# A change to a kernel

A Trainium2 kernel in raw Bass. Each change is traced through the code before it is run; then its result is given, and at the end why.

## The inputs

From the reference program:

~~~python
D_MODEL = 1024
BATCH = 1
SEQ = 1024
DEPTH = 2
DEC_BATCH = 8
DEC_SEQ = 4
PAST_LEN = 4096
PAGE_SIZE = 128
N_HEADS = 8
NOPE_DIM = 64
ROPE_DIM = 32
V_DIM = 64
Q_LORA = 256
KV_LORA = 128
MLA_WIDTH = N_HEADS * V_DIM
GM_GROUPS = 8
GM_HEAD_DIM = 64
GM_WIDTH = GM_GROUPS * GM_HEAD_DIM
CHUNK = 128
IN_WIDTH = Q_LORA + KV_LORA + ROPE_DIM + 2 * GM_WIDTH
D_FF = 4 * D_MODEL
ROPE_THETA = 10000.0
EPS = 1e-6
Q_BLOCK = 128
ATTN_SCALE = (NOPE_DIM + ROPE_DIM) ** -0.5
NEG_INF = -1e30
kernel_name = "hybrid_mla_chunk_gmlp_decode_step"
_drawn_inputs = setup_inputs
def setup_inputs(seed: int = 0) -> dict:
    key = jax.random.key(seed)
    ks = jax.random.split(key, 24)
    n_pages = PAST_LEN // PAGE_SIZE
    n_phys = (DEC_BATCH * n_pages * 5) // 4
    f32 = jnp.float32
    def nrm(k, shape, scale=1.0):
        return jax.random.normal(k, shape, f32) * scale
    def gain(k, shape):
        return 1.0 + 0.1 * jax.random.normal(k, shape, f32)
    page_table = jax.random.permutation(ks[4], n_phys)[:DEC_BATCH * n_pages]
    page_table = page_table.reshape(DEC_BATCH, n_pages).astype(jnp.int32)
    return {
        "x_prompt": nrm(ks[0], (BATCH, SEQ, D_MODEL)),
        "x_sample": nrm(ks[1], (DEC_BATCH, DEC_SEQ, D_MODEL)),
        "cache_kv_latent": nrm(ks[2], (DEPTH, n_phys, PAGE_SIZE, KV_LORA)),
        "cache_k_rope": nrm(ks[3], (DEPTH, n_phys, PAGE_SIZE, ROPE_DIM)),
        "page_table": page_table,
        "norm_mix_pre": gain(ks[5], (DEPTH, D_MODEL)),
        "norm_mix_post": gain(ks[6], (DEPTH, D_MODEL)),
        "w_in": nrm(ks[7], (DEPTH, D_MODEL, IN_WIDTH), D_MODEL ** -0.5),
        "q_norm": gain(ks[8], (DEPTH, Q_LORA)),
        "w_uq": nrm(ks[9], (DEPTH, Q_LORA, N_HEADS, NOPE_DIM + ROPE_DIM), Q_LORA ** -0.5),
        "kv_norm": gain(ks[10], (DEPTH, KV_LORA)),
        "w_uk": nrm(ks[11], (DEPTH, KV_LORA, N_HEADS, NOPE_DIM), KV_LORA ** -0.5),
        "w_uv": nrm(ks[12], (DEPTH, KV_LORA, N_HEADS, V_DIM), KV_LORA ** -0.5),
        "v_norm": gain(ks[13], (DEPTH, GM_WIDTH)),
        "w_spatial": nrm(ks[14], (DEPTH, GM_GROUPS, CHUNK, CHUNK), CHUNK ** -0.5),
        "b_spatial": gain(ks[15], (DEPTH, GM_GROUPS, CHUNK)),
        "w_out": nrm(ks[16], (DEPTH, MLA_WIDTH + GM_WIDTH, D_MODEL), (MLA_WIDTH + GM_WIDTH) ** -0.5),
        "norm_ffn_pre": gain(ks[17], (DEPTH, D_MODEL)),
        "norm_ffn_post": gain(ks[18], (DEPTH, D_MODEL)),
        "w_ff_up": nrm(ks[19], (DEPTH, D_MODEL, D_FF), D_MODEL ** -0.5),
        "w_ff_down": nrm(ks[20], (DEPTH, D_FF, D_MODEL), D_FF ** -0.5),
    }
def setup_inputs(seed=0):
    import zlib
    import numpy as np
    out = dict(_drawn_inputs(seed))
    spreads = {}
    factors = {'cache_k_rope': 4.425, 'q_norm': 5.904}
    for name, (base, spread) in spreads.items():
        noise = np.random.default_rng([zlib.crc32(name.encode()), seed]).standard_normal(out[name].shape)
        drawn = base * np.exp(spread * noise) if base else spread * noise
        out[name] = __import__('jax').numpy.asarray(drawn.astype(out[name].dtype))
    for name, factor in factors.items():
        out[name] = (out[name] * factor).astype(out[name].dtype)
    return out
~~~

## The kernel

This version passes the check below. Parts that the changes do not touch are left out, as marked.

~~~python
from contextlib import ExitStack
import numpy as np
import concourse.bass as bass
from concourse import mybir
F32 = mybir.dt.float32
F32R = mybir.dt.float32r
I32 = mybir.dt.int32
ALU = mybir.AluOpType
ACT = mybir.ActivationFunctionType
AX = mybir.AxisListType
P = 128
D = 1024
# ... lines 13 to 17 left out
TOK = SEQ + NS
NG, GW = 3, TOK // 3
NB = SEQ // P
# ... lines 21 to 26 left out
PAST, PAGE = 4096, 128
# ... lines 28 to 45 left out
UNITS_LAYER = UNITS_IN + UNITS_OUT + UNITS_UP + UNITS_DOWN
# ... lines 47 to 61 left out
C_TRIG, C_ID, C_TRI, C_TRIL, C_NEW, C_WD = 0, TOK, TOK + P, TOK + 2 * P, TOK + 3 * P, TOK + 3 * P + 2 * NS
C_ROW = C_WD + NS
C_ALL = C_ROW + 1
QUADS, QB = DB // 4, 4
CHUNKS = PAST // 512
STEPS = QUADS * CHUNKS
CBUFS = 3
PAIRS = HEADS // 2
KQ = NOPE + ROPE
# ... lines 71 to 100 stand in the diff
        table.append((key, eng, done[eng]))
    return table, {row[0]: n for n, row in enumerate(table)}
RING, RING_AT = ring_table()
RING_ACT = sum(row[1] == "act" for row in RING)
RING_DVE = len(RING) - RING_ACT
class Count:
    def __init__(self, sem, per_layer, credit=0):
        self.sem, self.per, self.credit = sem, per_layer, credit
class Pos:
    def __init__(self, layer, ahead={}):
        self.layer, self.k, self.base, self.ahead = layer, dict(ahead), [], ahead
    def value(self, s, more=0):
        v = self.layer * s.per + (s.credit + self.k.get(s, 0) + more)
        for i, steps in self.base:
            if s in steps:
                v = v + i * steps[s]
        return v
    def whole(self, s, n):
        return self.layer * s.per + (s.credit + n)
    def step(self, s, n=1):
        self.k[s] = self.k.get(s, 0) + n
    def enter(self, i, steps):
        self.base.append((i, steps))
        self.at = dict(self.k)
# ... lines 125 to 133 left out
def build(nc, xT, wst, gains, pre, wuq, wuk, wuv, wsp, bsp, cache_c, cache_k, pages, consts,
          yT, o_cp, o_kp, o_cs, o_ks, o_vs, x_spill):
    with ExitStack() as ctx:
# ... lines 137 to 179 left out
        stat = sb("stat", [P, 64])
# ... lines 181 to 184 left out
        ident = cst[:, C_ID - TOK:C_ID - TOK + P]
# ... lines 186 to 217 left out
        oacc = [zf[:, 9856:9984], cnf[:, 1024:1152]]
        olat = [cnf[:, 1152:1280], zf[:, 0:128]]
# ... lines 220 to 231 left out
        S = {}
# ... lines 233 to 242 left out
        acc_free = count("acc_free", UNITS_LAYER, 4)
# ... lines 244 to 269 left out
        outs = count("outs", 16 * 4)
# ... lines 271 to 288 left out
        gate_l = count("gate_l", NB + 1)
# ... lines 290 to 304 left out
        exped = count("exped", HALVES)
        p_new = count("p_new", HALVES)
        t_full = count("t_full", len(RING))
        t_act = count("t_act", RING_ACT)
# ... lines 309 to 315 left out
        ds_full = count("ds_full", STEPS + QUADS)
# ... lines 317 to 321 left out
        on_new = count("on_new", QUADS)
# ... lines 323 to 384 left out
        def ring_bank(key):
            return ps[4 + RING_AT[key] % 2]
# ... lines 387 to 653 left out
        def _(pool):
# ... lines 655 to 659 left out
            for l in range(DEPTH):
# ... lines 661 to 769 left out
                pool.wait_ge(gate_l.sem, at.value(gate_l, NB + 1))
# ... lines 771 to 776 left out
                pool.wait_ge(t_full.sem, at.value(t_full, len(RING)))
# ... lines 778 to 829 left out
        def _(act):
# ... lines 831 to 868 left out
            def high_h(ks, gain):
                for k in ks:
                    act.wait_ge(x_new.sem, at.value(x_new, k + 1 - KD))
                    act.activation(hh[:, k, :], x[:, k, :], ACT.Copy, scale=gain[:, k:k + 1]).then_inc(hh_new.sem, 1)
# ... lines 873 to 885 left out
            def high_w(s, raw_value, free_value):
                act.wait_ge(raw_in[s].sem, raw_value)
                act.wait_ge(wfree.sem, free_value)
                act.activation(wh[:, s, :], raw[:, s, :], ACT.Copy).then_inc(w_hi.sem, 1)
# ... lines 890 to 894 left out
            def first_high(ks):
                for k in ks:
                    act.activation(hh[:, k, :], x[:, k, :], ACT.Copy, scale=gpre[:, k:k + 1]).then_inc(hh_new.sem, 1)
# ... lines 898 to 907 left out
            act.activation(trir[:, :], tri, ACT.Copy).then_inc(s_rnd, 1)
            for l in range(DEPTH):
# ... lines 910 to 914 left out
                for first, n in ((Z_Q, 2), (Z_C, 1), (Z_V, 4)):
                    act.wait_ge(acc_free.sem, at.value(acc_free, first + n - 2))
# ... lines 917 to 921 left out
                    if first == Z_C:
                        act.wait_ge(qz_new.sem, at.value(qz_new, 1))
                        act.activation(qh, z[:, Z_Q:Z_Q + 2, :], ACT.Copy).then_inc(qh_new.sem, 1)
                    roots(n * P, rin2)
                def take_v(t):
# ... lines 927 to 930 left out
                    act.activation(vn[0:m, t % 2, :], ps[6][0:m, :], ACT.Copy).then_inc(vt_free.sem, 1)
                def take_q(t):
                    act.wait_ge(q_full.sem, at.value(q_full, t + 1))
                    act.activation(groups(qs[0][0:NOPE, t, :]), acc(t)[0:NOPE], ACT.Copy).then_inc(q_act.sem, 1)
                def gate_high(t):
                    act.wait_ge(gated.sem, at.value(gated, t + 1))
                    act.activation(hh[:, 4:8, tok(t)], z[:, Z_U:Z_U + 4, tok(t)], ACT.Copy).then_inc(gate_h.sem, 1)
                def take_vals(kb):
                    act.wait_ge(v_full.sem, at.value(v_full, kb + 1))
                    act.activation(vals[:, kb, :], val_bank(kb), ACT.Copy).then_inc(v_act.sem, 1)
                def take_cn(n):
                    act.wait_ge(ct_full.sem, at.value(ct_full, n + 1))
                    src = ps[6 if n == 1 else 7][:, 0:480].rearrange("p (t n) -> p t n", t=3)
                    if n < 2:
                        act.activation(cn[:, 3 * n:3 * n + 3, :], src, ACT.Copy).then_inc(ct_free.sem, 1)
                    else:
                        act.activation(cn[:, 6:8, :], src[:, 0:2], ACT.Copy)
                        act.activation(cn[0:NS, 8, :], src[0:NS, 2], ACT.Copy).then_inc(ct_free.sem, 1)
                act.wait_ge(wkc_full.sem, at.value(wkc_full, 1))
                act.activation(wkc, ps[7][:, :], ACT.Copy).then_inc(wkc_new.sem, 1)
# ... lines 951 to 962 left out
                def take_key(u, h):
                    act.wait_ge(k_full.sem, at.value(k_full, 2 * u + h + 1))
                    act.activation(keys[0:NOPE, 2 * u, 512 * h:512 * h + 512], key_bank(u, h)[0:NOPE, :],
                                   ACT.Copy).then_inc(k_act.sem, 1)
                def turned(key):
                    n = RING_AT[key]
                    assert RING[n][1] == "act"
                    act.wait_ge(t_full.sem, at.value(t_full, n + 1))
                def exps(i):
                    j, e = JOBS[i // 2][1], i % 2
                    act.wait_ge(nmax.sem, at.value(nmax, i + 1))
                    act.activation(probs[e][:, 0:(j + 1) * P], s_of(e, j), ACT.Exp, bias=stat[:, 32 + e:33 + e],
                                   accum_out=stat[:, 36 + e:37 + e]).then_inc(exped.sem, 1)
                def take_o(k):
                    u, j = JOBS[k]
                    act.wait_ge(o_full.sem, at.value(o_full, k + 1))
                    if k % 2 == 0:
                        act.wait_ge(do_full.sem, at.value(do_full, out_of_step(k // 2) - 1))
                    act.activation(hh[:, u, tok(j)], prompt_o, ACT.Copy).then_inc(o_hi.sem, 1)
                def take_pt(i):
                    n = min(4, JOBS[i // 2][1] + 1)
                    turned(("p", i, 0))
                    act.activation(pts[2 * (i % 2)][:, 0:n, :],
                                   ring_bank(("p", i, 0))[:, 0:n * P].rearrange("p (k n) -> p k n", k=n),
                                   ACT.Copy).then_inc(t_act.sem, 1)
                def take_keys(c, b):
                    turned(("d", c, b))
                    act.activation(ctt[b], ring_bank(("d", c, b)), ACT.Copy).then_inc(t_act.sem, 1)
                def new_exp(quad):
                    act.wait_ge(dmax.sem, at.value(dmax, quad * (CHUNKS + 1) + 1))
                    act.activation(pd[:, 0:NS], ps[7][:, 0:NS], ACT.Exp, bias=stat[:, 10:11],
                                   accum_out=stat[:, 14:15]).then_inc(dexp.sem, 1)
                def new_pt(quad):
                    turned(("n", quad))
                    act.activation(ptn, ring_bank(("n", quad))[0:NS, 0:P], ACT.Copy).then_inc(t_act.sem, 1)
                def step_exp(c):
                    s = (c % CHUNKS + 1) % 2
                    act.wait_ge(dmax.sem, at.value(dmax, c + c // CHUNKS + 2))
                    act.activation(pd, ps[7][:, :], ACT.Exp, bias=stat[:, 10 + s:11 + s],
                                   accum_out=stat[:, 14 + s:15 + s]).then_inc(dexp.sem, 1)
                    act.activation(stat[:, 12 + s:13 + s], stat[:, 10 + (1 - s):11 + (1 - s)], ACT.Exp,
                                   bias=stat[:, 10 + s:11 + s], scale=-1.0).then_inc(dscale.sem, 1)
                def step_pt(c):
                    turned(("x", c))
                    act.activation(ptd, ring_bank(("x", c)).rearrange("p (r n) -> p r n", r=4),
                                   ACT.Copy).then_inc(t_act.sem, 1)
                def more_keys(u):
                    turned(("k", u, 0))
                    bank = ring_bank(("k", u, 0))
                    act.activation(keys[0:NOPE, 2 * (u % 2), 0:512], bank[0:NOPE, :], ACT.Copy)
                    act.activation(keys[0:NOPE, 2 * (u % 2) + 1, 0:512], bank[NOPE:P, :], ACT.Copy).then_inc(t_act.sem, 1)
                gate_high(NB)
                act.wait_ge(qa_full.sem, at.value(qa_full, 1))
                act.activation(qd.rearrange("p (x h t) -> p h x t", x=DB, h=HEADS),
                               ps[6][:, 0:256].rearrange("p (h x t) -> p h x t", h=HEADS, x=DB),
                               ACT.Copy).then_inc(qa_new.sem, 1)
# ... lines 1019 to 1021 left out
                take_vals(0)
                take_vals(2)
                take_cn(0)
                take_cn(1)
                take_vals(4)
                exps(0)
                exps(1)
                take_key(1, 0)
# ... lines 1030 to 1064 stand in the diff
                act.wait_ge(uv_full.sem, at.value(uv_full, 1))
                act.activation(hh[:, 0:4, SEQ:TOK], ps[6][:, 0:P].rearrange("p (u n) -> p u n", u=4),
                               ACT.Copy).then_inc(uv_hi.sem, 1)
                at.step(acc_full, UNITS_IN - 2)
                for m in range(UNITS_OUT - 2):
                    if m == UNITS_OUT - 3:
                        high_w(1, at.whole(raw_in[1], raw_of(1) - 16), at.whole(wfree, T_OUT - 2 + KD - 2))
                    at.step(acc_full)
# ... lines 1073 to 1081 left out
                    act.activation(groups(z[:, m, :]), acc(m), ACT.Copy,
                                   scale=gn[:, G_MIX_POST + m:G_MIX_POST + m + 1]).then_inc(acc_free.sem, 1)
                def take_last(g):
# ... lines 1085 to 1091 left out
                    for u in range(2):
                        ins = act.activation(z[:, 6 + u, cols(g)], two_banks(g)[:, u, :], ACT.Copy,
# ... lines 1094 to 1096 left out
                    else:
                        ins.then_inc(acc_free.sem, 2)
# ... lines 1099 to 1107 left out
                def scaled(k):
                    return act.activation(z[:, k, :], x[:, k, :], ACT.Copy, scale=gn[:, G_FFN_PRE + k:G_FFN_PRE + k + 1])
# ... lines 1110 to 1118 left out
                def high_hid(t, ks, src):
                    act.activation(hid_of(t, hidh)[:, ks, :], src[:, ks, :], ACT.Copy).then_inc(hid_h.sem, 1)
# ... lines 1121 to 1127 left out
                def high_down(s, n, src):
                    act.wait_ge(wfree.sem, at.value(wfree, n - 2))
                    act.activation(wh[:, s, :], src, ACT.Copy).then_inc(dn_hi.sem, 1)
                def high_first(s, free, src):
                    act.wait_ge(wfree.sem, at.value(wfree, free))
                    act.activation(wh[:, s, :], src, ACT.Copy).then_inc(dn_hi.sem, 1)
                def copy_first(f, units):
                    i, half = PRODUCTS[f][4]
                    for n in units:
                        act.wait_ge(dn_full.sem, at.value(dn_full, PH * f + n + 1))
                        act.activation(quarter(4 * i + TURN[n], half), dn_banks(TURN[n]), ACT.Copy).then_inc(dn_act.sem, 1)
# ... lines 1139 to 1191 left out
                def high_cw(src, free=None, n=0):
                    if free is not None:
                        act.wait_ge(free.sem, at.value(free, n))
                    act.activation(cw[:, 0, 0:TW], src, ACT.Copy).then_inc(cw_hi.sem, 1)
                def high_t(out, src):
                    act.activation(out, src, ACT.Copy).then_inc(t_hi.sem, 1)
# ... lines 1198 to 1204 left out
                def copies(f, st, row, half):
                    for u in range(2):
                        act.wait_ge(up_full.sem, at.value(up_full, 2 * f + u + 1))
                        act.activation(quarter(8 + 2 * row + u, half), up_banks(st, u), ACT.Copy).then_inc(up_act.sem, 1)
# ... lines 1209 to 1301 left out
                def last_hid(row, half, part):
                    act.drain()
                    act.activation(hidh[:, 2 * row:2 * row + 2, HB * half:HB * half + HB], part, ACT.Copy).then_inc(hid_h.sem, 1)
# ... lines 1305 to 1316 left out
                for m in range(4):
                    if m == 3:
                        high_w(1, at.whole(raw_in[1], raw_in[1].per), at.whole(wfree, OPS_STREAM - 2))
                    act.wait_ge(acc_free.sem, at.whole(acc_free, down + m + 1))
# ... lines 1321 to 1326 left out
                def take_down(a, g):
                    if g < NG - 1:
                        act.wait_ge(pg_free.sem, at.whole(pg_free, 2 + 2 * g + a + 1))
                    else:
                        act.wait_ge(acc_free.sem, at.whole(acc_free, down + 4 + 2 * a + 2))
# ... lines 1332 to 1359 left out
        def _(dve):
# ... lines 1361 to 1393 left out
            for l in range(DEPTH):
# ... lines 1395 to 1458 left out
                def take_z(*units):
                    for u in units:
# ... lines 1461 to 1463 left out
                        dve.tensor_tensor(groups(z[:, u, :]), acc(u), groups(rinv[:, :]),
                                          ALU.mult).then_inc(acc_free.sem, 1)
# ... lines 1466 to 1535 left out
                def gate_low(t):
                    dve.wait_ge(gate_h.sem, at.value(gate_h, t + 1))
                    dve.tensor_tensor(hl[:, 4:8, tok(t)], z[:, Z_U:Z_U + 4, tok(t)], hh[:, 4:8, tok(t)].bitcast(F32),
                                      ALU.subtract).then_inc(gate_l.sem, 1)
# ... lines 1540 to 1583 left out
                def turned(key):
                    n = RING_AT[key]
                    assert RING[n][1] == "dve"
                    dve.wait_ge(t_full.sem, at.value(t_full, n + 1))
                def maxima(i):
                    j, e = JOBS[i // 2][1], i % 2
                    dve.wait_ge(s_full.sem, at.value(s_full, i + 1))
                    dve.tensor_reduce(stat[:, 32 + e:33 + e], s_of(e, j), AX.X, ALU.max,
                                      negate=True).then_inc(nmax.sem, 1)
                def normalise(i):
                    j, e = JOBS[i // 2][1], i % 2
                    dve.wait_ge(exped.sem, at.value(exped, i + 1))
                    dve.reciprocal(stat[:, 44 + e:45 + e], stat[:, 36 + e:37 + e])
                    dve.drain()
                    w = (j + 1) * P
                    dve.tensor_scalar(probs[e][:, 0:w], probs[e][:, 0:w], stat[:, 44 + e:45 + e], None,
                                      ALU.mult).then_inc(p_new.sem, 1)
                def take_o(k):
                    u, j = JOBS[k]
                    dve.wait_ge(o_hi.sem, at.value(o_hi, k + 1))
                    dve.tensor_tensor(hl[:, u, tok(j)], prompt_o, hh[:, u, tok(j)].bitcast(F32),
                                      ALU.subtract).then_inc(o_new.sem, 1)
                def take_pt(i):
                    n = JOBS[i // 2][1] - 3
                    turned(("p", i, 1))
                    dve.tensor_copy(pts[2 * (i % 2) + 1][:, 0:n, :],
                                    ring_bank(("p", i, 1))[:, 0:n * P].rearrange(
                                        "p (k n) -> p k n", k=n)).then_inc(t_dve.sem, 1)
                def take_keys(c, b):
                    turned(("d", c, b))
                    dve.tensor_copy(ctt[b], ring_bank(("d", c, b))).then_inc(t_dve.sem, 1)
# ... lines 1615 to 1619 left out
                def more_keys(u):
                    turned(("k", u, 1))
                    bank = ring_bank(("k", u, 1))
                    dve.tensor_copy(keys[0:NOPE, 2 * (u % 2), 512:1024], bank[0:NOPE, :])
                    dve.tensor_copy(keys[0:NOPE, 2 * (u % 2) + 1, 512:1024], bank[NOPE:P, :]).then_inc(t_dve.sem, 1)
                def new_max(quad):
                    dve.wait_ge(ds_full.sem, at.value(ds_full, quad * (CHUNKS + 1) + 1))
                    dve.tensor_tensor(ps[7][:, 0:NS], ps[7][:, 0:NS],
                                      cst[:, C_NEW - TOK + NS * quad:C_NEW - TOK + NS * quad + NS], ALU.add)
                    dve.drain()
                    dve.tensor_reduce(stat[:, 10:11], ps[7][:, 0:NS], AX.X, ALU.max,
                                      negate=True).then_inc(dmax.sem, 1)
                def new_out(quad):
                    first = quad * (CHUNKS + 1) + 1
                    dve.wait_ge(dexp.sem, at.value(dexp, first))
                    dve.tensor_copy(stat[:, 23:24], stat[:, 14:15])
                    dve.wait_ge(do_full.sem, at.value(do_full, first))
                    dve.tensor_copy(oacc[quad], new_o).then_inc(do_free.sem, 1)
                    dve.drain()
                def step_max(c):
                    s = (c % CHUNKS + 1) % 2
                    dve.wait_ge(ds_full.sem, at.value(ds_full, c + c // CHUNKS + 2))
                    dve.tensor_reduce(stat[:, 22:23], ps[7][:, :], AX.X, ALU.max, negate=True)
                    dve.drain()
                    dve.tensor_tensor(stat[:, 10 + s:11 + s], stat[:, 22:23], stat[:, 10 + 1 - s:11 + 1 - s],
                                      ALU.min).then_inc(dmax.sem, 1)
                def step_sum(c):
                    s = (c % CHUNKS + 1) % 2
                    dve.wait_ge(dscale.sem, at.value(dscale, c + 1))
                    dve.scalar_tensor_tensor(out=stat[:, 23:24], in0=stat[:, 23:24], scalar=stat[:, 12 + s:13 + s],
                                             in1=stat[:, 14 + s:15 + s], op0=ALU.mult, op1=ALU.add)
                    dve.tensor_copy(stat[:, 6 + s:7 + s], stat[:, 12 + s:13 + s])
                    dve.drain()
                def step_out(c):
                    s = (c % CHUNKS + 1) % 2
                    quad = c // CHUNKS
                    dve.wait_ge(do_full.sem, at.value(do_full, out_of_step(c)))
                    dve.scalar_tensor_tensor(out=oacc[quad], in0=oacc[quad], scalar=stat[:, 6 + s:7 + s],
                                             in1=paged_o, op0=ALU.mult, op1=ALU.add).then_inc(do_free.sem, 1)
                    dve.drain()
                    if c % CHUNKS == CHUNKS - 1:
# ... lines 1661 to 1666 stand in the diff
                take_key(0, 1)
                take_vals(1)
                take_vals(3)
                low_w(0, at.whole(w_hi, 1))
                paged_ropes()
                take_vals(5)
                low_w(1, at.whole(w_hi, 2))
                maxima(0)
                maxima(1)
                take_key(1, 0)
# ... lines 1677 to 1712 stand in the diff
                dve.tensor_tensor(hl[:, 0:4, SEQ:TOK], ps[6][:, 0:P].rearrange("p (u n) -> p u n", u=4),
                                  hh[:, 0:4, SEQ:TOK].bitcast(F32), ALU.subtract).then_inc(uv_new.sem, 1)
                for m in range(UNITS_OUT - 2):
                    if m == UNITS_OUT - 3:
                        low_w(1, at.whole(w_hi, 3))
                    accumulate(m)
                    if m == 2:
# ... lines 1720 to 1738 left out
                def parts_of(first, second=False):
# ... lines 1740 to 1766 left out
                    def relu(j):
                        at.step(acc_full)
                        dve.wait_ge(acc_full.sem, at.value(acc_full))
                        dve.scalar_tensor_tensor(out=groups(z[:, 8 + j, :]), in0=acc(j), scalar=0.0,
                                                 in1=groups(rinv[:, :]), op0=ALU.max,
                                                 op1=ALU.mult).then_inc(acc_free.sem, 1)
# ... lines 1773 to 1898 left out
                def block_of():
# ... lines 1900 to 1926 left out
                    for m in range(4):
# ... lines 1928 to 1935 left out
                        dve.tensor_tensor(groups(z[:, m, :]), acc(m), groups(z[:, m, :]),
                                          ALU.add).then_inc(acc_free.sem, 1)
# ... lines 1938 to 1950 left out
                def take_down(a, g):
# ... lines 1952 to 1960 left out
                    else:
                        ins.then_inc(acc_free.sem, 2)
# ... lines 1963 to 1993 left out
        def _(pe):
# ... lines 1995 to 2014 left out
            for l in range(DEPTH):
                at = Pos(l)
                def take_tile():
                    at.step(split)
                    pe.wait_ge(split.sem, at.value(split))
# ... lines 2020 to 2110 left out
                def q_unit(t):
                    if t % 4 == 0:
                        take_tile()
                    if t < 2:
                        pe.wait_ge(acc_free.sem, at.value(acc_free, t - 1))
# ... lines 2116 to 2160 left out
                def keys_of(u, h, bank):
                    return pe.matmul(bank, wkc[:, u * P:u * P + P], z[:, Z_C, 512 * h:512 * h + 512], start=True, stop=True)
# ... lines 2163 to 2186 left out
                def evicted(n):
                    _, eng, done = RING[n]
                    if eng == "act":
                        pe.wait_ge(t_act.sem, at.value(t_act, done))
                    else:
                        pe.wait_ge(t_dve.sem, at.value(t_dve, done))
                def ring(key):
                    n = RING_AT[key]
                    if n >= 2:
                        evicted(n - 2)
                    return ring_bank(key)
                def scores(i, h):
                    u, j = JOBS[i // 2]
                    e = i % 2
                    if h == 0 and i >= 2:
                        pe.wait_ge(exped.sem, at.value(exped, i - 1))
# ... lines 2203 to 2205 left out
                    last = h == j // 4
# ... lines 2207 to 2211 left out
                def turn_p(i, n):
                    j, e = JOBS[i // 2][1], i % 2
                    if n == 0:
                        pe.wait_ge(p_new.sem, at.value(p_new, i + 1))
                    bank = ring(("p", i, n))
                    for kb in range(4 * n, min(j + 1, 4 * n + 4)):
                        ins = pe.transpose(bank[:, (kb % 4) * P:(kb % 4 + 1) * P], probs[e][:, kb * P:(kb + 1) * P], ident)
                    ins.then_inc(t_full.sem, 1)
                def values(k):
# ... lines 2221 to 2239 left out
                def turn_keys(c, b):
                    s = c % CBUFS
                    if b == 0:
                        at.step(cache_in[s], 64 * QB)
                        pe.wait_ge(cache_in[s].sem, at.value(cache_in[s]))
                    bank = ring(("d", c, b))
                    for r in range(4):
                        ins = pe.transpose(bank[:, r * P:(r + 1) * P], cks[s][:, b, r, :], ident)
                    ins.then_inc(t_full.sem, 1)
                def step_scores(c):
# ... lines 2250 to 2259 left out
                def step_turn(c):
                    pe.wait_ge(dexp.sem, at.value(dexp, c + c // CHUNKS + 2))
                    bank = ring(("x", c))
                    for r in range(4):
                        ins = pe.transpose(bank[:, r * P:(r + 1) * P], pd[:, r * P:(r + 1) * P], ident)
                    ins.then_inc(t_full.sem, 1)
                def step_values(c):
                    s = c % CBUFS
                    evicted(RING_AT["x", c])
                    for r in range(4):
                        for b in range(QB):
                            ins = pe.matmul(paged_o[rows_of(b), :], ptd[:, r, rows_of(b)], cks[s][:, b, r, :],
                                            start=(r == 0), stop=(r == 3), skip_group_check=True,
                                            tile_position=(0, 32 * b))
                    ins.then_inc(do_full.sem, 1)
                    at.step(do_free)
                def new_scores(quad):
# ... lines 2277 to 2279 left out
                    if quad:
                        pe.wait_ge(dexp.sem, at.value(dexp, CHUNKS + 1))
# ... lines 2282 to 2286 left out
                def new_turn(quad):
                    pe.wait_ge(dexp.sem, at.value(dexp, quad * (CHUNKS + 1) + 1))
                    bank = ring(("n", quad))
                    pe.transpose(bank[0:NS, 0:P], pd[:, 0:NS], ident).then_inc(t_full.sem, 1)
                def new_values(quad):
                    evicted(RING_AT["n", quad])
                    pe.matmul(new_o, ptn, cn[0:NS, NB, 0:CL], start=True,
                              stop=True).then_inc(do_full.sem, 1)
                    at.step(do_free)
                def out_part(u, ks, gs=range(NG), first=4, last=3):
                    for k in ks:
                        ins = passes(wh[:, u, k * P:k * P + P], wl[:, u, k * P:k * P + P], hh, hl, u, k, gs,
                                     k == first, k == last)
                    return ins
                keys_of(0, 0, key_bank(0, 0)[:, :]).then_inc(k_full.sem, 1)
                keys_of(0, 1, key_bank(0, 1)[:, :]).then_inc(k_full.sem, 1)
# ... lines 2303 to 2317 left out
                assert JOBS[0][1] < 4
                scores(0, 0)
                scores(1, 0)
                pe.wait_ge(v_act.sem, at.value(v_act, 3))
                keys_of(1, 0, key_bank(1, 0)[:, :]).then_inc(k_full.sem, 1)
                pe.wait_ge(v_dve.sem, at.value(v_dve, 3))
                keys_of(1, 1, key_bank(1, 1)[:, :]).then_inc(k_full.sem, 1)
                vals_of(6)
                vals_of(7)
                pe.wait_ge(ct_free.sem, at.value(ct_free, 1))
                turn_c(2)
                pe.wait_ge(k_act.sem, at.value(k_act, 4))
# ... lines 2330 to 2385 stand in the diff
                pe.wait_ge(acc_free.sem, at.value(acc_free, -2))
                evicted(len(RING) - 2)
                evicted(len(RING) - 1)
                out_part(1, (4, 5))
                pe.wait_ge(o_new.sem, at.value(o_new))
                pe.wait_ge(do_free.sem, at.value(do_free))
                step_values(STEPS - 1)
                out_part(1, (6, 7))
                pe.wait_ge(on_new.sem, at.value(on_new, 2))
                pe.transpose(ps[7][:, 0:P], oacc[1], ident).then_inc(of_full.sem, 1)
                pe.wait_ge(o_new.sem, at.value(o_new))
                out_part(0, (0,), (0, 1))
# ... lines 2398 to 2400 left out
                for quad in range(QUADS):
                    lat = olat[quad].rearrange("p (b h t) -> p h b t", b=QB, h=HEADS)
# ... lines 2403 to 2408 left out
                out_part(1, (0,), (0, 1))
                pe.wait_ge(uv_new.sem, at.value(uv_new, 1))
                out_part(0, (0,), (2,))
                out_part(0, (1, 2, 3)).then_inc(acc_full.sem, 1)
                held[0] = 1
                out_part(1, (0,), (2,))
                out_part(1, (1, 2, 3)).then_inc(acc_full.sem, 1)
                at.step(acc_full, 2)
                held[0] = 1
                take_tile()
                at.step(acc_free)
                pe.wait_ge(acc_free.sem, at.value(acc_free, -2))
# ... lines 2421 to 2426 left out
                for m in range(3, UNITS_OUT - 2):
                    take_tile()
                    dense(m % 2, lambda k: k * P, KD, hh, hl, m % 2, True)
                for g in range(NG):
                    for u in range(2):
                        if g == 0:
                            take_tile()
                            at.step(acc_free)
                            pe.wait_ge(acc_free.sem, at.value(acc_free, -2))
# ... lines 2436 to 2445 left out
                def up(j, ready=None):
                    take_tile()
                    dense(j % 2, lambda k: k * P, KD, hh, hl, j, True, ready)
                def ups(second=False, last=False):
                    operand = {0: (t_lo, 1), 2: (t_lo, 2), 3: (hq1_in, 32), 5: (t_lo, 3), 6: (t_lo, 4)} if second else {
                        0: (hq1_in, 0), 2: (hq3_in, 0), 3: (hq1_in, 32), 5: (hq3_in, 32), 6: (hq1_in, 64)}
                    for f, (s, kh, nh, st, fresh) in enumerate(UPS):
                        if s < 2:
                            take_tile()
# ... lines 2455 to 2494 left out
                def downs(early=False):
                    for f, (s, t, ready, fresh, _) in enumerate(PRODUCTS):
# ... lines 2497 to 2507 left out
                        for i, u in enumerate(TURN):
# ... lines 2509 to 2514 left out
                            elif early and u in (0, 2):
                                pe.wait_ge(acc_free.sem, at.value(acc_free, u // 2 - 1))
# ... lines 2517 to 2564 left out
                def out_taken(g):
                    if g == 0:
                        pe.wait_ge(pg_free.sem, at.whole(pg_free, 2))
                    else:
                        pe.wait_ge(acc_free.sem, at.value(acc_free))
# ... lines 2570 to 2587 left out
                for g in range(NG):
                    for a in range(2):
                        if g == 0:
                            take_tile()
                        if a == 0 and g == 0:
                            pe.wait_ge(acc_free.sem, at.value(acc_free, -1))
                        if (g, a) == (0, 1):
                            pe.wait_ge(acc_free.sem, at.value(acc_free))
# ... lines 2596 to 2611 left out
                if l < DEPTH - 1:
                    def down_taken(g):
                        pe.wait_ge(acc_free.sem, at.value(acc_free, 2 if g == 0 else 4))
                    next_pair(down_taken, 7)
                else:
# ... lines 2617 to 2620 left out
                    pe.wait_ge(acc_free.sem, at.whole(acc_free, taken + 2))
# ... lines 2622 to 2638 left out
                    pe.wait_ge(acc_free.sem, at.whole(acc_free, taken + 4))
# ... lines 2640 to 2668 left out
def kernel(**inputs):
# ... lines 2670 to 2711 left out
    outs = [nc.dram_tensor(k, s, F32, kind="ExternalOutput").ap() for k, s in shapes.items()]
# ... lines 2713 to 2720 left out
~~~

## The check

Each version is built for the chip and then run in the instruction-level simulator with its race detector on. The run must end, and the outputs must be finite and agree with the reference within bounds. A version can fail by a data race, a semaphore race, a deadlock, NaN or inf, wrong values, a read of memory that it has not written, or a refusal by the build. The simulator fills memory that was never written with NaN and refuses most reads of bytes that still belong to an earlier tile. The race detector takes semaphore waits and drains, with what follows from them, as order. Queue order serves between TensorE's matmuls and transposes, except in the row-tile case below; on another engine it does not order a compute instruction's write after an earlier compute instruction's read, whatever the distance. It also counts as data races, when nothing orders them, two engines on one PSUM bank and 32-partition quadrant, reads included; two matmuls from different row tiles of one tiling mode into one bank and quadrant; and two Pool instructions in which different Q7 cores both read or both write the same 16 partitions, the cores being counted from each operand's start partition. A wait on an engine's compute instruction covers its earlier compute instructions. Most reads of SBUF or PSUM bytes last written under another tensor's name are refused, padding included.

## Change 1, to the kernel above

~~~diff
--- before.py
+++ after.py
@@ -71,30 +71,31 @@
 EARLY = 3
 JOBS = [(u, j) for u in range(PAIRS) for j in ([0, 7, 1, 6, 2, 5, 3, 4] if u < PAIRS - 1 else [4, 3, 5, 2, 6, 1, 7, 0])]
 HALVES = 2 * len(JOBS)
+WIDE_LAST = [JOBS[2 * c + 1][1] >= 4 for c in range(STEPS)]
 K_AT = {19: (2, 0), 23: (2, 1), 35: (3, 0), 39: (3, 1)}
 def ring_table():
     order = []
-    for i in range(HALVES):
-        ph, c = i % 4, i // 4
-        big = JOBS[i // 2][1] >= 4
-        if ph == 0 and c > 0:
+    for c in range(STEPS):
+        i = 4 * c
+        if c > 0:
             order.append((("x", c - 1), "act"))
-        order.append((("p", i, 0), "act"))
-        if big:
-            order.append((("p", i, 1), "dve"))
-        if ph == 0:
-            order += [(("d", c, 0), "act"), (("d", c, 1), "act")]
-        if ph == 1:
-            order += [(("d", c, 2), "dve"), (("d", c, 3), "act")]
-            if c % CHUNKS == 0:
-                order.append((("n", c // CHUNKS), "act"))
-        if ph == 3:
-            if i in K_AT:
-                order.append((("k",) + K_AT[i], "act" if K_AT[i][1] == 0 else "dve"))
-            if c == STEPS - 1:
-                order.append((("x", c), "act"))
-            if c == CHUNKS:
-                order.append((("f", 0), "act"))
+        for h in range(2):
+            order.append((("p", i + h, 0), "act"))
+            if not WIDE_LAST[c]:
+                order.append((("p", i + h, 1), "dve"))
+            order += [(("d", c, 2 * h), "dve" if h else "act"), (("d", c, 2 * h + 1), "act")]
+        if c % CHUNKS == 0:
+            order.append((("n", c // CHUNKS), "act"))
+        for h in range(2, 4):
+            order.append((("p", i + h, 0), "act"))
+            if WIDE_LAST[c]:
+                order.append((("p", i + h, 1), "dve"))
+        if i + 3 in K_AT:
+            order.append((("k",) + K_AT[i + 3], "act" if K_AT[i + 3][1] == 0 else "dve"))
+        if c == STEPS - 1:
+            order.append((("x", c), "act"))
+        if c == CHUNKS:
+            order.append((("f", 0), "act"))
     table, done = [], {"act": 0, "dve": 0}
     for key, eng in order:
         done[eng] += 1
@@ -1030,35 +1031,41 @@
                 take_key(1, 1)
                 take_vals(6)
                 take_cn(2)
-                for i in range(HALVES):
-                    k, ph, c = i // 2, i % 4, i // 4
-                    if 0 < i < HALVES - 1:
-                        exps(i + 1)
-                    if i % 2 == 0 and k > 0:
-                        take_o(k - 1)
-                    if ph == 0 and c > 0:
+                for c in range(STEPS):
+                    i, wide_last, first = 4 * c, WIDE_LAST[c], c % CHUNKS == 0
+                    if c > 0:
+                        if wide_last:
+                            exps(i + 1)
+                        take_o(2 * c - 1)
                         step_pt(c - 1)
                     take_pt(i)
-                    if ph == 0:
-                        take_keys(c, 0)
-                        take_keys(c, 1)
-                    if ph == 1:
-                        if c % CHUNKS == 0:
-                            new_exp(c // CHUNKS)
-                        take_keys(c, 3)
-                        if c % CHUNKS == 0:
-                            if c == 0:
-                                act.wait_ge(outs.sem, at.value(outs, 64))
-                            new_pt(c // CHUNKS)
-                    if ph == 3:
-                        step_exp(c)
-                        if i in K_AT and K_AT[i][1] == 0:
-                            more_keys(K_AT[i][0])
-                        if c == STEPS - 1:
-                            step_pt(c)
-                        if c == CHUNKS:
-                            turned(("f", 0))
-                            act.activation(olat[0], ring_bank(("f", 0))[:, 0:P], ACT.Copy).then_inc(t_act.sem, 1)
+                    if c > 0 and not wide_last:
+                        exps(i + 1)
+                    take_keys(c, 0)
+                    take_keys(c, 1)
+                    take_pt(i + 1)
+                    exps(i + 2)
+                    if first:
+                        new_exp(c // CHUNKS)
+                    take_keys(c, 3)
+                    if c == 0:
+                        act.wait_ge(outs.sem, at.value(outs, 64))
+                    if first:
+                        new_pt(c // CHUNKS)
+                    exps(i + 3)
+                    take_o(2 * c)
+                    take_pt(i + 2)
+                    take_pt(i + 3)
+                    if c < STEPS - 1:
+                        exps(i + 4)
+                    step_exp(c)
+                    if i + 3 in K_AT and K_AT[i + 3][1] == 0:
+                        more_keys(K_AT[i + 3][0])
+                    if c == STEPS - 1:
+                        step_pt(c)
+                    if c == CHUNKS:
+                        turned(("f", 0))
+                        act.activation(olat[0], ring_bank(("f", 0))[:, 0:P], ACT.Copy).then_inc(t_act.sem, 1)
                 take_o(len(JOBS) - 1)
                 act.wait_ge(of_full.sem, at.value(of_full, 1))
                 act.activation(olat[1], ps[7][:, 0:P], ACT.Copy).then_inc(ol_new.sem, 1)
@@ -1661,6 +1668,7 @@
                         dve.reciprocal(stat[:, 22:23], stat[:, 23:24])
                         dve.drain()
                         dve.tensor_scalar(oacc[quad], oacc[quad], stat[:, 22:23], None, ALU.mult).then_inc(on_new.sem, 1)
+                        dve.drain()
                 gate_low(NB)
                 dve.wait_ge(vs_out.sem, at.value(vs_out, 16))
                 take_key(0, 0)
@@ -1677,36 +1685,50 @@
                 take_key(1, 1)
                 normalise(0)
                 take_vals(7)
-                for i in range(HALVES):
-                    k, ph, c = i // 2, i % 4, i // 4
-                    big = JOBS[k][1] >= 4
-                    if i % 2 == 0 and k > 0:
-                        take_o(k - 1)
-                    if ph == 2 and c > 0:
-                        step_out(c - 1)
-                    if big:
+                for c in range(STEPS):
+                    i, wide_last, first, last = 4 * c, WIDE_LAST[c], c % CHUNKS == 0, c == STEPS - 1
+                    if c > 0:
+                        take_o(2 * c - 1)
+                    if not wide_last:
                         take_pt(i)
-                    if i + 1 < HALVES:
-                        normalise(i + 1)
-                    if ph == 0 and c > 0:
+                    normalise(i + 1)
+                    if c > 0:
                         take_ropes(c)
-                    if ph == 1:
+                    maxima(i + 2)
+                    if first:
+                        new_max(c // CHUNKS)
+                    if wide_last:
                         take_keys(c, 2)
                         if c == 0:
                             dve.wait_ge(outs.sem, at.value(outs, 64))
                             take_ropes(c)
-                    if i + 2 < HALVES:
-                        maxima(i + 2)
-                    if ph == 0 and c % CHUNKS == 0:
-                        new_max(c // CHUNKS)
-                    if ph == 2:
+                        normalise(i + 2)
+                    else:
+                        take_pt(i + 1)
+                        normalise(i + 2)
+                        take_keys(c, 2)
+                    maxima(i + 3)
+                    normalise(i + 3)
+                    take_o(2 * c)
+                    if c > 0:
+                        step_out(c - 1)
+                    if wide_last:
+                        take_pt(i + 2)
                         step_max(c)
-                        if c % CHUNKS == 0:
-                            new_out(c // CHUNKS)
-                    if ph == 3:
-                        if i in K_AT and K_AT[i][1] == 1:
-                            more_keys(K_AT[i][0])
-                        step_sum(c)
+                    if first:
+                        new_out(c // CHUNKS)
+                    if not last:
+                        maxima(i + 4)
+                    if wide_last:
+                        take_pt(i + 3)
+                    else:
+                        step_max(c)
+                    if not last:
+                        normalise(i + 4)
+                        maxima(i + 5)
+                    if i + 3 in K_AT and K_AT[i + 3][1] == 1:
+                        more_keys(K_AT[i + 3][0])
+                    step_sum(c)
                 take_o(len(JOBS) - 1)
                 step_out(STEPS - 1)
                 dve.wait_ge(uv_hi.sem, at.value(uv_hi, 1))
@@ -2330,56 +2352,59 @@
                 pe.wait_ge(k_dve.sem, at.value(k_dve, 4))
                 pe.wait_ge(v_act.sem, at.value(v_act, 4))
                 pe.wait_ge(v_dve.sem, at.value(v_dve, 4))
-                for i in range(HALVES):
-                    k, ph, c = i // 2, i % 4, i // 4
-                    big = JOBS[k][1] >= 4
-                    next_big = i + 2 < HALVES and JOBS[k + 1][1] >= 4
-                    if i % 2 == 0 and k > 0:
-                        values(k - 1)
-                    if ph == 0 and c > 0:
+                def following(i):
+                    if i < HALVES:
+                        scores(i, 0)
+                        if JOBS[i // 2][1] >= 4:
+                            scores(i, 1)
+                for c in range(STEPS):
+                    i, wide_last, first = 4 * c, WIDE_LAST[c], c % CHUNKS == 0
+                    if c > 0:
+                        values(2 * c - 1)
                         step_turn(c - 1)
-                    if ph == 2:
-                        if c > 0:
-                            step_values(c - 1)
-                        if c % CHUNKS == 0:
-                            new_values(c // CHUNKS)
-                    turn_p(i, 0)
-                    if i + 2 < HALVES:
-                        scores(i + 2, 0)
-                    if big:
-                        turn_p(i, 1)
-                    if ph == 0:
-                        turn_keys(c, 0)
-                    if ph == 1:
-                        turn_keys(c, 2)
-                    if next_big:
-                        scores(i + 2, 1)
-                    if ph == 0:
-                        turn_keys(c, 1)
-                        if c % CHUNKS == 0:
+                    for h in range(2):
+                        turn_p(i + h, 0)
+                        scores(i + h + 2, 0)
+                        if not wide_last:
+                            turn_p(i + h, 1)
+                        turn_keys(c, 2 * h)
+                        if wide_last:
+                            scores(i + h + 2, 1)
+                        turn_keys(c, 2 * h + 1)
+                        if first and h == 0:
                             new_scores(c // CHUNKS)
-                    if ph == 1:
-                        turn_keys(c, 3)
-                        if c % CHUNKS == 0:
+                        if first and h == 1:
                             new_turn(c // CHUNKS)
-                    if ph == 2:
+                    values(2 * c)
+                    if c > 0:
+                        step_values(c - 1)
+                    if first:
+                        new_values(c // CHUNKS)
+                    turn_p(i + 2, 0)
+                    if wide_last:
+                        turn_p(i + 2, 1)
                         step_scores(c)
-                    if ph == 3:
-                        if i in K_AT:
-                            u, h = K_AT[i]
-                            keys_of(u, h, ring(("k", u, h))).then_inc(t_full.sem, 1)
-                        if c == STEPS - 1:
-                            take_tile()
-                            at.step(acc_free)
-                            pe.wait_ge(acc_free.sem, at.value(acc_free, -2))
-                            pe.wait_ge(exped.sem, at.value(exped, HALVES))
-                            pe.wait_ge(gate_l.sem, at.value(gate_l, NB + 1))
-                            out_part(0, (4, 5, 6, 7))
-                        if c == STEPS - 1:
-                            step_turn(c)
-                        if c == CHUNKS:
-                            pe.wait_ge(on_new.sem, at.value(on_new, 1))
-                            pe.transpose(ring(("f", 0))[:, 0:P], oacc[0], ident).then_inc(t_full.sem, 1)
+                    following(i + 4)
+                    if not wide_last:
+                        step_scores(c)
+                    turn_p(i + 3, 0)
+                    if wide_last:
+                        turn_p(i + 3, 1)
+                    following(i + 5)
+                    if i + 3 in K_AT:
+                        u, h = K_AT[i + 3]
+                        keys_of(u, h, ring(("k", u, h))).then_inc(t_full.sem, 1)
+                    if c == STEPS - 1:
+                        take_tile()
+                        at.step(acc_free)
+                        pe.wait_ge(acc_free.sem, at.value(acc_free, -2))
+                        pe.wait_ge(exped.sem, at.value(exped, HALVES))
+                        pe.wait_ge(gate_l.sem, at.value(gate_l, NB + 1))
+                        out_part(0, (4, 5, 6, 7))
+                        step_turn(c)
+                    if c == CHUNKS:
+                        pe.wait_ge(on_new.sem, at.value(on_new, 1))
+                        pe.transpose(ring(("f", 0))[:, 0:P], oacc[0], ident).then_inc(t_full.sem, 1)
                 values(len(JOBS) - 1)
                 take_tile()
                 at.step(acc_free)
~~~

### Trace

1. Hunks in order.
- Tables: adds `WIDE_LAST`; `ring_table` loops over c and names banks `ps[4]`/`ps[5]`, `t_full`, `t_act`, `t_dve`.
- ACT loop: `take_pt(i+1)` moves before `exps(i+2)`, `take_pt(i+3)` before `exps(i+4)`; `exps(i+1)` depends on `wide_last`.
- `step_out`: a `dve.drain()` after the final `tensor_scalar` (`stat[:, 22:23]`, `oacc`).
- DVE loop: `normalise`, `maxima`, `step_max`, `new_out` move; `stat` columns 6, 7, 10-15, 22, 23, 32, 33, 36, 37, 44, 45.
- PE loop: `step_scores(c)` moves before `following(i+4)` for wide c; `scores(i+4,0)` moves after `turn_p(i+2,1)`.

2. Numbers. QUADS=2, CHUNKS=8, STEPS=16, 32 JOBS, HALVES=64. Pairs for u<3 are (0,7),(1,6),(2,5),(3,4): `WIDE_LAST` is true for c=0..11. For u=3 they are (4,3),(5,2),(6,1),(7,0): false for c=12..15. Each pair has exactly one job with j>=4, so `not WIDE_LAST[c]` equals the old `big` of the first job.

3. Does the ring order change? Old, per c: x(c-1), p(i,0), [p(i,1)], d0, d1, p(i+1,0), [p(i+1,1)], d2 (dve), d3, n, p(i+2..), p(i+3..), k, x, f. New: h=0 gives d0 "act", d1 "act"; h=1 gives d2 "dve", d3 "act". The table is identical. The PE still turns in this order. ACT evicts x, p(i), d0, d1, p(i+1), d3, n, p(i+2), p(i+3), k, x, f. DVE evicts d2, p(i+2,1), p(i+3,1) when wide (and k at c=5 and c=9) and p(i,1), p(i+1,1), d2 otherwise. Both match the `done` counts.

4. Counts. `exps`: 0 and 1 before the loop; c=0 gives 2,3,4; later trips i+1..i+4; c=15 gives 61,62,63. `maxima`: 0,1 before, then i+2..i+5. At c=0 that is 2,3,4,5; at c=1, `maxima(i + 2)` is 6. So each trip runs i+2, i+3, i+4, i+5 and the next starts at i+6: 6,7,8,9, then 10. Wait values stay consecutive only if i+2 of trip c+1 is 4c+6, which holds; total 64.

5. `normalise`. Before the loop `normalise(0)`. Trip c=0: `normalise(i + 1)`=1, 2, 3, then `normalise(i + 4)`=4. Trip c=1: 5,6,7,8. Trip 15: 61,62,63. Each once, 64 increments of `p_new`.

6. Wide trip, c=0, first half. Does a cycle form? PE `turn_p(0,0)` has p_new 1; `scores(2,0)` waits `exped` 1, met. d0, d1 are turned; ACT evicts p0, d0, d1. `turn_p(1,0)` needs `normalise(1)`, first in the DVE trip, and the eviction of d0. ACT `take_pt(1)` follows, then `exps(2)` needs `maxima(2)`, which needs only `scores(2,1)` issued at h=0. DVE `new_max(0)` needs `new_scores`, also h=0. d2 needs p(1,0)... entry n-2 is d1, evicted. d3 needs p(1,0) evicted, done. n needs d2 evicted (DVE, after `new_max`) and `new_exp`. Every wait points backward in time.

7. Wide trip, second half. DVE: `normalise(2)`, `maxima(3)`, `normalise(3)` (needs `exps(3)`, after `new_pt`, which needs n turned, done), `take_o(0)`. PE `values(0)` precedes; its body is left out. `turn_p(2,0)` needs d3 evicted, `turn_p(2,1)` needs n evicted. DVE `take_pt(2)`, `step_max(0)` needs `step_scores(0)`, whose waits are left out; it follows d3, n and `new_values`. `new_out(0)`, then `maxima(4)` from `following(4)`, which waits `exped` 3. `turn_p(3,0)` needs p(2,0) evicted by ACT after `take_o(0)`. ACT `take_pt(3)`, `exps(4)`, `step_exp(0)`. The chain runs through.

8. ACT `take_o(2c)` waits `do_full` at `out_of_step(c) - 1`, in the same relative place as before; for c=0 or 8 the function is left out. PE `step_values(c-1)` and `new_values` keep their place after `values(2c)`, so satisfiability is unchanged.

9. `probs[e]`. Is `exps(i+2)` ordered after the PE read `turn_p(i)`? `nmax` follows `scores(i+2)`. Wide, h: `turn_p(i+h,0)` precedes the scores on the PE, and a wait covers earlier instructions. Narrow, h: `scores(i+h+2,0)` is the last half (j<4) and precedes `turn_p(i+h,1)`, which reads `probs[e][:, 4P:]`; `exps` writes only (j+1)P <= 4P columns. Disjoint. `following(i+4)` now comes after both turns.

10. `stat[:, 36+e]`: `exps(i+2)` after the `reciprocal` of `normalise(i)`: p_new → `turn_p(i,0)` → scores → nmax. `stat[:, 44+e]`: `reciprocal` of i+2 overwrites what `tensor_scalar` of i read; its `exped` wait follows from the same `p_new` chain. `stat[:, 32+e]`: `maxima(i+2)` after `exps(i)` through `pe.wait_ge(exped, i - 1)`. Score bank against `maxima(i)`: nmax → exped → that wait. All closed.

11. `stat[:, 22:23]`. Wide c=8: `step_out(7)` reads it in `tensor_scalar`; `take_pt`, then `step_max(8)` writes it with no `normalise` between. The added `dve.drain()` orders the two. At c=8, `new_max(1)` writes `stat[:, 10]` before `step_out(7)`, as before. `step_max(c)` writes 22 after the `tensor_tensor` of `step_max(c-1)` read it; the drain in `step_sum(c-1)` lies between.

12. `stat[:, 23]`. `new_out(1)` writes it after the `reciprocal` of `step_out(7)`, with drains between; `step_sum(8)` follows `new_out`'s drain. `new_out` reads `stat[:, 14]`; `step_exp(c)` with s=1 writes 15, and the next (s=0) writes 14 after `dmax`, long after. `new_exp(1)` writes 14 after `step_sum(7)` (s=0) read it: `new_max(1)` follows that drain.

13. Does `step_sum(c)` read `stat[:, 14+s]` in order? It waits `dscale`, on the instruction after the `dexp` one, which covers it. `step_exp(c+2)` rewrites 12+s and 14+s after `dmax`, behind the drain.

14. PSUM banks. `ps[7]`: `step_max`, `step_exp` are chained by `ds_full`, `dmax`, `dexp`. The banks of `new_o`, `paged_o`, `prompt_o` and `s_of` are left out. The `do_full` wait in ACT `take_o` suggests shared banks. DVE order `take_o(2c)`, `step_out(c-1)`, `new_out` is kept, and `step_out`'s drain precedes `take_pt(i+2)`, so `turn_p(i+3,1)`'s eviction wait orders it before `values(2c+1)` on wide trips. On narrow trips `turn_p(i+4,0)` comes later than `values(2c+1)`; the order came before from `normalise(i+3)`, which now precedes `step_out(c-1)`.

15. Follow that. Old: `step_out(c-1)`, drain, `normalise(i+3)` → p_new → `turn_p(i+3,0)` → `values(2c+1)` writing `prompt_o`. New, narrow c before the last: the printed PE waits before `values(2c+1)` cover DVE only up to `normalise(i+3)` and d2, unless `values` waits `do_free`. The PE keeps `at.step(do_free)` after `step_values`, and the tail prints `pe.wait_ge(do_free...)`; the in-loop wait is in left-out lines. For c=12..14, `step_scores(c)` and `step_turn` wait only `dexp`, and `step_turn(c)` follows `values`. No printed line shows a shared bank, so the point stays open.

16. Narrow trip liveness, c=12: ACT `take_pt(48)`, `exps(49)`; DVE `take_pt(48)`, `normalise(49)`, `maxima(50)`, `take_pt(49)`, `normalise(50)`, d2. ACT `take_pt(49)` needs p_new 50 and d0 evicted; `exps(50)` follows; d2 needs p(49,0), d3 needs p(49,1). ACT `take_keys(c,3)` then runs. `maxima(53)` precedes `step_sum`, and `following(53)` waits `exps(51)`. No cycle.

17. Weighing. Ring order, counts and liveness hold on the printed lines; no fault is shown. The riskiest new access is `step_max(8)` writing `stat[:, 22:23]` after `step_out(7)`, closed by the added `dve.drain()`. The possible bank conflict of steps 14-15 rests on unseen lines. The forecast is a pass, with a data race as the remaining risk.

Verdict before the run: it passes the check (chance of passing: 62 in 100).

### Result

The version passed the check. It also gave the right result on a Trainium2 chip.

## Why change 1 passed

A near version failed with a data race:

~~~text
RaceCondition: Single-core race (core 0)
WRITE(stat) without proper synchronization with prior op READ(stat) which is DVE instruction #353, but this WRITE is only synchronized with DVE instructions through #352.
Prior Instruction I-9106 : DVE TensorScalarPtr out=[dt.float32@z_set+9856:[[12672, 128], [1, 128]]] in=[dt.float32@z_set+9856:[[12672, 128], [1, 128]], dt.float32@stat_set+22:[[64, 128], [1, 1]]] op0=AluOpType.mult reverse0=False op1=AluOpType.bypass reverse1=False apply_transpose=False is_tensor_scalar_addr=False is_scalar_tensor_tensor=False is_tensor_tensor_scan=False negate_second_output=False  update:S[on_new]++1
[cut]
~~~

From that version to this one:

~~~diff
--- before.py
+++ after.py
@@ -1669,4 +1669,5 @@
                         dve.drain()
                         dve.tensor_scalar(oacc[quad], oacc[quad], stat[:, 22:23], None, ALU.mult).then_inc(on_new.sem, 1)
+                        dve.drain()
                 gate_low(NB)
                 dve.wait_ge(vs_out.sem, at.value(vs_out, 16))
~~~

The fragile place is `stat[:, 22:23]` on the Vector engine. In `step_out`, when `c % CHUNKS == CHUNKS - 1`, the closing `dve.tensor_scalar(oacc[quad], oacc[quad], stat[:, 22:23], None, ALU.mult)` reads that column as its scalar. On trip c=8, where `wide_last` is true, the new loop runs `step_out(7)`, `take_pt(34)` and then `step_max(8)`, whose `tensor_reduce` writes `stat[:, 22:23]`.

The check's rule decides the case: outside TensorE, queue order does not order a compute instruction's write after an earlier compute instruction's read; only waits and drains, with what follows from them, do. The old loop had the same three calls, but `normalise(35)` and its `dve.drain()` stood before `step_max(8)`. The reordering puts that `normalise` before `step_out`. The `t_full` wait of `take_pt(34)` traces back, in the printed lines, on the Vector side only to the `p_new` of `normalise(34)`, which precedes `step_out(7)`.

The added `dve.drain()` after the `tensor_scalar` restores the order. The near version lacks only that line. Its message names I-9106, a TensorScalarPtr reading `stat_set+22`, with `z_set+9856` as output (`oacc[0]`) and an update of `on_new`. The write is synchronized through #352 while the read is #353. The writer is cut from the message; in the printed lines the next write of that column is the `tensor_reduce` of `step_max(8)`. The near version on a chip: not run.

The trace in hindsight. The forecast was right. Step 11 decided it: `step_max(8)` writes `stat[:, 22:23]` after `step_out(7)`, ordered by the added drain.

Step 9 is true, and an order holds that it did not use. On narrow trips ACT `take_pt(i + 1)` precedes `exps(i + 2)` and needs `p(i+1,0)`, which TensorE issues after `turn_p(i,1)`, so that write and that read are ordered as well as on different columns. Step 15 is false in "`step_scores(c)` and `step_turn` wait only `dexp`": `step_turn` also waits for an eviction through `ring`, and the waits of `step_scores` are left out.

Steps 7, 8, 14 and 15 rested on left-out lines. The pass settles the bank doubt of steps 14 and 15 for the checker: no race was reported.

To carry over. When a reordering moves a helper that contains a `dve.drain()`, list the same-engine read-then-write pairs on scratch columns such as `stat` that this drain used to separate. Check them on the rare trips too, such as the last chunk of a quad.
